# Hybrid attention block with gated branches and a convolutional feed-forward network

A Trainium2 kernel in Tile, and a series of changes to it. Each change is traced through the code, then its result is given.

The kernel normalises its input, runs three attention branches, gates and projects them, and ends with a feed-forward network whose down-projection fills two blocks of 1024 columns. Weights arrive through the sync queue, the scalar engine rounds a high part, the vector engine subtracts it to get a low part, and the tensor engine adds three products per term into PSUM. During the up-projection, `add_on()` is called once per tick to advance the `weight_sums` generators, which store sums of down-projection weights in DRAM. Each letter of `PLANS` then becomes steps: an "e" gives two steps and eight block products for a pair of k-tiles, and an "s" gives four steps and seven products, with activation sums that `forms(p)` puts into `sf` or into pieces of `aT` already used. The final loop prepares weights two steps ahead, issues a step's matmuls, runs what was queued at that step and calls `tick()`, while `keep` holds the loads and vector work in written order.

## The inputs

The reference program's inputs, by name, type and shape:

~~~text
x: float32 [1, 256, 2048]
mem: float32 [1, 256, 2048]
g_mix: float32 [1, 2048]
w_in: float32 [1, 2048, 11270]
b_forget: float32 [1, 6]
g_q_fox: float32 [1, 128]
g_k_fox: float32 [1, 128]
g_mem: float32 [1, 2048]
w_mem_kv: float32 [1, 2048, 1024]
g_q_mem: float32 [1, 128]
g_k_mem: float32 [1, 128]
w_br_fox: float32 [1, 768, 2048]
w_br_sb: float32 [1, 768, 2048]
w_br_mem: float32 [1, 512, 2048]
b_gate: float32 [1, 3, 2048]
w_out: float32 [1, 2048, 2048]
g_ffn: float32 [1, 2048]
w_up: float32 [1, 2048, 11264]
conv_w: float32 [1, 3, 11264]
conv_b: float32 [1, 11264]
w_down: float32 [1, 5632, 2048]
~~~

## The kernel

This version passes the check below. Parts that the changes do not touch are left out, as marked.

~~~python
from collections import deque
from contextlib import ExitStack
import concourse.bass as bass
import concourse.tile as tile
from concourse import mybir
from concourse.masks import make_identity
from concourse._compat import with_exitstack
F32 = mybir.dt.float32
F32R = mybir.dt.float32r
AF = mybir.ActivationFunctionType
ALU = mybir.AluOpType
AX = mybir.AxisListType
P = 128
S = 256
NT = S // P
D = 2048
KT = D // P
HD = 128
N_FOX, N_SB, N_MEM = 6, 6, 4
FOX_W, SB_W, MEM_W = N_FOX * HD, N_SB * HD, N_MEM * HD
D_FF = 5632
FT = D_FF // P
EPS = 1e-6
SCALE = HD ** -0.5
NEG = -3.0e38
C_LOGIT = 3 * FOX_W
C_SB = C_LOGIT + N_FOX
C_MQ = C_SB + 3 * SB_W
C_GATE = C_MQ + MEM_W
PIECE = 1024
WBUFS = 4
SBUFS = 4
BLOCKS = 14
WINDOW = 2
PLANS = ("eeeee" + "se" * 5 + "sse" + "s" + "eee", "e" + "se" * 3 + "sse" * 4 + "see")
AHEAD = 2
GATE_PLANS = (("e" * 8, "esesesee", "esesesee"), ("eeesesee", "esesesee", "esesesee"))
GATE_SEVENS = 3
OUT_PLANS = ("eeesesee", "eeesesee")
OUT_SEVENS = 2
NSEVEN = tuple(plan.count("s") for plan in PLANS)
@with_exitstack
def hybrid_block(
    ctx: ExitStack,
    tc: tile.TileContext,
    x: bass.AP,
# ... lines 47 to 67 left out
):
    nc = tc.nc
    nc.scalar.preload_act_table_set("natural_log_exp_and_others")
    cst = ctx.enter_context(tc.tile_pool(name="cst", bufs=1))
    wp = ctx.enter_context(tc.tile_pool(name="wp", bufs=WBUFS))
    xt_pool = ctx.enter_context(tc.tile_pool(name="xt_pool", bufs=1))
    sm = ctx.enter_context(tc.tile_pool(name="sm", bufs=4))
    idle = cst.tile([P, 384], mybir.dt.bfloat16, name="idle")
    nc.vector.memset(idle, 0.0)
    sm_pad = sm.tile([P, 160], F32, tag="pad", bufs=1, name="sm_pad")
    nc.gpsimd.memset(sm_pad, 0.0)
    ppx = ctx.enter_context(ExitStack())
    pp = ppx.enter_context(tc.tile_pool(name="pp", bufs=8, space=bass.MemoryType.PSUM))
    xrs = ctx.enter_context(ExitStack())
    xrp = xrs.enter_context(tc.tile_pool(name="xrp", bufs=1, side="right", reuse_waits="tile"))
    dram = ctx.enter_context(tc.tile_pool(name="dram", bufs=1, space=bass.MemoryType.DRAM))
    pp2 = []
    def bank(name):
        if pp2:
            return two_banks(name)[:, 0]
        return pp.tile([P, 512], F32, tag="bank", name=name)
    spare = bank("spare")
    def keep_busy(n):
        for _ in range(n):
            tc.keep_in_program_order(
                nc.tensor.matmul(spare[:, :384], lhsT=idle[:, :P], rhs=idle, start=True, stop=True)
            )
    waiting, active, window = deque(), [], [WINDOW]
    def later(gen):
        waiting.append(gen)
    def tick():
        while waiting and len(active) < window[0]:
            active.append([waiting.popleft(), 0])
        for a in list(active):
            if a[1] > 0:
                a[1] -= 1
                continue
            try:
                a[1] = next(a[0]) or 0
            except StopIteration:
                active.remove(a)
    issued = set()
    def until(*names):
        while not issued.issuperset(names):
            yield
    def finish():
        while waiting or active:
            tick()
    pinned, in_order = [True], [False]
    def pin(ins):
        if pinned[0]:
            tc.keep_in_program_order(ins)
    def piece(src, a, n, name):
        raw = wp.tile([P, PIECE], F32, tag="raw", name=f"raw_{name}")
        hi = wp.tile([P, PIECE], F32R, tag="hi", bufs=SBUFS, name=f"hi_{name}")
        lo = wp.tile([P, PIECE], F32R, tag="lo", bufs=SBUFS, name=f"lo_{name}")
        m = a * n
        load = nc.sync.dma_start(raw[:, :m].rearrange("p (a n) -> p a n", a=a), src)
        if pinned[0] or in_order[0]:
            tc.keep_in_program_order(load)
        pin(nc.scalar.copy(hi[:, :m], raw[:, :m]))
        pin(nc.vector.tensor_tensor(lo[:, :m], raw[:, :m], hi[:, :m].bitcast(F32), ALU.subtract))
        return (
            hi[:, :m].rearrange("p (a n) -> p a n", a=a),
            lo[:, :m].rearrange("p (a n) -> p a n", a=a),
        )
    def passes(o, xk, t, wh, wl, first, last):
        xh = xk[:, t * P : (t + 1) * P]
        xl = xk[:, S + t * P : S + (t + 1) * P]
        nc.tensor.matmul(o, lhsT=xh, rhs=wh, start=first, stop=False)
        nc.tensor.matmul(o, lhsT=xl, rhs=wh, start=False, stop=False)
        nc.tensor.matmul(o, lhsT=xh, rhs=wl, start=False, stop=last)
    def product(x_of, w, nk, n0, n, name):
        ps = [bank(f"{name}_{t}") for t in range(NT)]
        wv = w.rearrange("(k p) n -> p k n", p=P)
        for k in range(0, nk, 2):
            a = min(2, nk - k)
            wh, wl = piece(wv[:, k : k + a, n0 : n0 + n], a, n, f"{name}_{k}")
            order = [(j, t) for j in range(a) for t in range(NT)]
            if k + a == nk:
# ... lines 148 to 152 left out
    def split_to(dst, src):
        nc.scalar.copy(dst[:, :S], src)
        nc.vector.tensor_tensor(dst[:, S:], src, dst[:, :S].bitcast(F32), ALU.subtract)
    def transposed(dst, src, g, k, name, between=None):
# ... lines 157 to 172 left out
        if between:
            low(0)
            between()
            high(1)
        else:
            high(1)
            low(0)
        low(1)
    ident = cst.tile([P, P], F32, name="ident")
    make_identity(nc, ident)
    xres = xrp.tile([P, NT, D], F32, name="xres")
    xv = x[0].rearrange("(t p) d -> p t d", p=P)
    mv = mem[0].rearrange("(t p) d -> p t d", p=P)
    memres = xt_pool.tile([P, NT, D], F32, tag="xt", name="memres")
    def load_rows(q, srcs, name):
        n = sum(r for _, r in srcs)
        rows = cst.tile([n, P], F32, name=f"rows_{name}")
        at_row = 0
        for src, r in srcs:
            q.dma_start(rows[at_row : at_row + r, :], src)
            at_row += r
        return rows
    def to_columns(rows, dst, name):
        n = rows.shape[0]
        ps = bank(f"cols_{name}")
        nc.tensor.transpose(ps[:, :n], rows, ident[:n, :n])
        pin(nc.vector.tensor_copy(dst, ps[:, :n]))
    tiles_of = lambda g: g.rearrange("(k p) -> k p", p=P)
    def mem_piece(k):
        pin(nc.sync.dma_start(memres[:, :, k * P : (k + 2) * P], mv[:, :, k * P : (k + 2) * P]))
    rows_mem = load_rows(nc.scalar, [(tiles_of(g_mem[0]), KT)], "mem")
    mem_piece(0)
    bfor = cst.tile([P, N_FOX], F32, name="bfor")
    ones = cst.tile([P, P], F32, name="ones")
    nc.gpsimd.memset(ones, 1.0)
    upto = cst.tile([P, P], F32, name="upto")
    nc.gpsimd.affine_select(
        upto, ones, pattern=[[1, P]], compare_op=ALU.is_ge, fill=0.0, base=0, channel_multiplier=-1
    )
    after = cst.tile([P, P], F32, name="after")
    nc.gpsimd.affine_select(
        after, ones, pattern=[[-1, P]], compare_op=ALU.is_gt, fill=0.0, base=0, channel_multiplier=1
    )
    qscale = cst.tile([P, 1], F32, name="qscale")
    nc.vector.memset(qscale, SCALE)
    keep_busy(7)
    gmem_c = cst.tile([P, KT], F32, name="gmem_c")
    to_columns(rows_mem, gmem_c, "mem")
    gmix_c = cst.tile([P, 2 * KT + 4], F32, name="gmix_c")
# ... lines 222 to 224 left out
    gh = cst.tile([P, 4], F32, name="gh")
    taps = cst.tile([P, 4, 2 * FT], F32, name="taps")
    def constants():
        rows_mix = load_rows(
            nc.gpsimd,
            [(tiles_of(g_mix[0]), KT), (tiles_of(g_ffn[0]), KT)]
            + [(g, 1) for g in (g_q_fox, g_k_fox, g_q_mem, g_k_mem)],
            "mix",
        )
        nc.gpsimd.dma_start(bfor, b_forget[0].partition_broadcast(P))
        taps_rows = block("taps_rows")[: 2 * FT, : 4 * P].rearrange("c (j p) -> c j p", p=P)
        nc.gpsimd.dma_start(taps_rows[:, :3], conv_w[0].rearrange("j (c p) -> c j p", p=P))
        nc.gpsimd.dma_start(taps_rows[:, 3], tiles_of(conv_b[0]))
        yield 3
        to_columns(rows_mix, gmix_c, "mix")
# ... lines 240 to 245 left out
    def rsqrt_mean(dst, ss, n, count, name):
        a = sm.tile([P, 16], F32, tag="nwa", name=f"nwa_{name}")
        t = sm.tile([P, 16], F32, tag="nwt", name=f"nwt_{name}")
        y = sm.tile([P, 16], F32, tag="nwy", name=f"nwy_{name}")
# ... lines 250 to 256 left out
    def square_part(ss, src, n, name):
        for t in range(NT):
            junk = sm.tile([P, 512], F32, tag="junk", bufs=2, name=f"junk_{name}_{t}_{n}")
            tc.keep_in_program_order(
                nc.scalar.activation(
                    junk, src[:, t, n * 512 : (n + 1) * 512], AF.Square, accum_out=ss[:, t, n : n + 1]
                )
            )
    def row_rstd(dst, ss, name):
        tot = sm.tile([P, NT], F32, tag="tot", name=f"tot_{name}")
        nc.vector.tensor_reduce(tot, ss, AX.X, ALU.add)
        rsqrt_mean(dst, tot, NT, D, name)
    rstd = cst.tile([P, NT], F32, name="rstd")
    rstd_m = cst.tile([P, NT], F32, name="rstd_m")
    rstd_f = cst.tile([P, NT], F32, name="rstd_f")
    ssm = cst.tile([P, NT, 4], F32, name="ssm")
    ssx = cst.tile([P, NT, 4], F32, name="ssx")
    ssf = cst.tile([P, NT, 4], F32, name="ssf")
    mix = ctx.enter_context(ExitStack())
    op = mix.enter_context(tc.tile_pool(name="op", bufs=1))
    bp = mix.enter_context(tc.tile_pool(name="bp", bufs=BLOCKS))
    gp = mix.enter_context(tc.tile_pool(name="gp", bufs=4))
    def block(name, dt=F32):
        return bp.tile([P, 1024], dt, tag="blk", name=name)
    def heads_of(b):
        return b.rearrange("p (h s) -> p h s", h=4)
    def rows_of(b):
        return b.rearrange("p (t n) -> p t n", t=NT)
    def plain_heads(ps, rs, name):
        y = rows_of(block(f"y_{name}"))
        for t in range(NT):
            nc.scalar.activation(y[:, t], ps[t], AF.Copy, scale=rs[:, t : t + 1])
        return y
    def norm_heads(ps, rs, name):
        y = plain_heads(ps, rs, name)
        ss = sm.tile([P, NT * 4], F32, tag="hss", name=f"hss_{name}")
        for t in range(NT):
            sq = sm.tile([P, 512], F32, tag="junk", bufs=2, name=f"sq_{name}_{t}")
# ... lines 295 to 298 left out
        r = sm.tile([P, NT * 4], F32, tag="hr", name=f"hr_{name}")
# ... lines 300 to 306 left out
    def heads_T(y, dst, gs, delay, name):
        yield delay
        for pr in range(2):
# ... lines 310 to 317 left out
            if gs[pr] is None:
                nc.vector.tensor_copy(out_v, ps)
            else:
                nc.vector.tensor_scalar(out_v, ps, gs[pr], None, ALU.mult)
            if pr == 0:
                yield
        issued.add(name)
    memT = op.tile([P, KT, 2 * S], F32R, tag="ot", name="memT")
    def x_piece(k):
        pin(nc.sync.dma_start(xres[:, :, k * P : (k + 2) * P], xv[:, :, k * P : (k + 2) * P]))
    def x_squares():
        for j in range(4):
            square_part(ssx, xres, j, "x")
            yield
        row_rstd(rstd, ssx, "x")
    kv = [[bank(f"kv_{c}_{t}") for t in range(NT)] for c in range(2)]
    kvw = w_mem_kv[0].rearrange("(k p) n -> p k n", p=P)
    def kv_part(k, c, wh, wl):
        for t in range(NT):
            passes(kv[c][t], memT[:, k], t, wh, wl, k == 0, k == KT - 1)
    kvp = {}
    def kv_half(k, c):
        wh, wl = piece(kvw[:, k : k + 1, c * 512 : (c + 1) * 512], 1, 512, f"kv{k}_{c}")
        kvp[k, c] = wh[:, 0], wl[:, 0]
    def kv_whole(k):
        wh, wl = piece(kvw[:, k : k + 1, :], 1, 1024, f"kv{k}")
        for c in range(2):
            cols = slice(c * 512, (c + 1) * 512)
            kvp[k, c] = wh[:, 0, cols], wl[:, 0, cols]
# ... lines 347 to 351 left out
    for k in range(KT):
# ... lines 353 to 372 left out
        if k == 9:
            row_rstd(rstd_m, ssm, "m")
            xT = xt_pool.tile([P, KT, 2 * S], F32R, tag="xt", name="xT")
# ... lines 376 to 390 left out
    oT = op.tile([P, N_FOX + N_SB + N_MEM, 2 * S], F32R, tag="ot", name="oT")
    def softmax_rows(dst, src, name):
        nm = sm.tile([P, 1], F32, tag="nm", name=f"nm_{name}")
        nc.vector.tensor_reduce(nm, src, AX.X, ALU.max, negate=True)
        rs = sm.tile([P, 1], F32, tag="rs", name=f"rs_{name}")
        nc.scalar.activation(dst, src, AF.Exp, bias=nm, accum_out=rs)
        nc.vector.reciprocal(rs, rs)
        nc.vector.tensor_scalar(dst, dst, rs, None, ALU.mult)
    def weighted(pT, v, h, oh, o):
        c = slice((h % 4) * HD, (h % 4 + 1) * HD)
        vh = v[h // 4]
        nc.tensor.matmul(o[:, :S], lhsT=vh[:, 0, c], rhs=pT[:, :S], start=True, stop=False)
        nc.tensor.matmul(o[:, P:S], lhsT=vh[:, 1, c], rhs=pT[:, S : S + P], start=False, stop=True)
        split_to(oT[:, oh, :], o[:, :S])
# ... lines 405 to 409 left out
    gxp = gx.enter_context(tc.tile_pool(name="gx", bufs=1, side="right", reuse_waits="tile"))
    rbc = cst.tile([P, S], F32, name="rbc")
    nrstd = cst.tile([P, NT], F32, name="nrstd")
    FS3, FS1, FS2, FS4 = range(4)
    xf = [gxp.tile([P, 4, 2, P], F32R, name=f"xf{p}") for p in range(GATE_SEVENS)]
    def x_forms(p):
        flat = xT[:, 2 * p : 2 * p + 3].rearrange("p k s -> p (k s)").bitcast(F32)
        v = flat[:, :1024].rearrange("p (k l t q) -> p k l t q", k=2, l=2, t=NT)
        d = sm.tile([P, 512], F32, tag="junk", bufs=2, name=f"xd_{p}").rearrange("p (f l q) -> p f l q", f=2, l=2)
# ... lines 419 to 477 left out
    fl = cst.tile([P, NT, N_FOX], F32, name="fl")
# ... lines 479 to 483 left out
    lf = cst.tile([P, NT, N_FOX], F32, name="lf")
    ab = cst.tile([P, NT, N_FOX], F32, name="ab")
    cq = cst.tile([P, NT, N_FOX], F32, name="cq")
# ... lines 487 to 490 left out
    def running_sums():
        yield 2
        cps = bank("cps")
        nc.tensor.matmul(cps[:, :N_FOX], lhsT=upto, rhs=lf[:, 0], start=True, stop=True)
        nc.tensor.matmul(cps[:, 8 : 8 + N_FOX], lhsT=ones, rhs=lf[:, 0], start=True, stop=False)
        nc.tensor.matmul(cps[:, 8 : 8 + N_FOX], lhsT=upto, rhs=lf[:, 1], start=False, stop=True)
        nc.vector.tensor_copy(cq[:, 0], cps[:, :N_FOX])
        nc.vector.tensor_copy(cq[:, 1], cps[:, 8 : 8 + N_FOX])
        issued.add("sums")
    def fox_head(h):
# ... lines 501 to 509 left out
        A = bank(f"fa_{h}")
        B = bank(f"fb_{h}")
# ... lines 512 to 544 left out
    def diagonal(a):
        for c in (0, S):
            nc.gpsimd.affine_select(
                a[:, c : c + P], a[:, c : c + P], pattern=[[1, P]], compare_op=ALU.is_gt,
                fill=0.0, base=0, channel_multiplier=-1,
            )
    def sb_head(h):
# ... lines 552 to 555 left out
        Z = bank(f"z_{h}")
# ... lines 557 to 605 left out
    def load_1k(src, name):
        at = ring[0][turns[0] % len(ring[0])]
        turns[0] += 1
        if at == "w":
            raw = wp.tile([P, PIECE], F32, tag="raw", name=name)
        elif at == "g":
            raw = gxp.tile([P, PIECE], F32, tag="more", name=name)
        else:
            raw = block(name)
        keep(nc.sync.dma_start(raw, src))
        return raw
    def halves(src, name):
        n = src.shape[1]
        hi = wp.tile([P, PIECE], F32R, tag="hi", bufs=SBUFS, name=f"hi_{name}")
        lo = wp.tile([P, PIECE], F32R, tag="lo", bufs=SBUFS, name=f"lo_{name}")
        pin(nc.scalar.copy(hi[:, :n], src))
        pin(nc.vector.tensor_tensor(lo[:, :n], src, hi[:, :n].bitcast(F32), ALU.subtract))
        return [(hi[:, i : i + 512], lo[:, i : i + 512]) for i in range(0, n, 512)]
    def triple(o, a, w, first=False, last=False):
        nc.tensor.matmul(o, lhsT=a[0], rhs=w[0], start=first, stop=False)
        nc.tensor.matmul(o, lhsT=a[1], rhs=w[0], start=False, stop=False)
        nc.tensor.matmul(o, lhsT=a[0], rhs=w[1], start=False, stop=last)
    def x_of(k, t):
        return xT[:, k, t * P : (t + 1) * P], xT[:, k, S + t * P : S + (t + 1) * P]
    def xf_of(p, f):
        return xf[p][:, f, 0], xf[p][:, f, 1]
    def by_eight(p, src, X, name, first, last, A):
        w = {}
        def make(k):
            def prep():
                w[k] = halves(load_1k(src(k), f"raw_{name}_{k}"), f"{name}_{k}")
            return prep
        def use(k):
            def run():
                if first and k == 2 * p:
                    X.extend(bank(f"{name}_x{i}") for i in range(4))
                for t in range(NT):
                    for n in range(2):
                        triple(X[2 * t + n], A(k, t), w[k][n], first and k == 2 * p)
            return run
        def close():
            for t in range(NT):
                for n in range(2):
                    for k in (2 * p, 2 * p + 1):
                        triple(X[2 * t + n], A(k, t), w[k][n], last=k == 2 * p + 1)
        k0, k1 = 2 * p, 2 * p + 1
        return [(make(k0), (lambda: None) if last else use(k0)), (make(k1), close if last else use(k1))]
    def by_seven(p, src, X, Y, name, first, last, A, F):
        k0, k1 = 2 * p, 2 * p + 1
        w, raw = {}, {}
        add = lambda o, i: keep(nc.vector.tensor_tensor(o, o, i, ALU.add))
        def p0():
            raw[0] = load_1k(src(k0), f"raw_{name}_{k0}")
            (w["00"],) = halves(raw[0][:, :512], f"{name}_{k0}")
        def p1():
            raw[1] = load_1k(src(k1), f"raw_{name}_{k1}")
            w["10"], w["11"] = halves(raw[1], f"{name}_{k1}")
            add(raw[0][:, :512], raw[0][:, 512:])
            add(raw[0][:, 512:], raw[1][:, 512:])
            add(raw[1][:, 512:], raw[0][:, :512])
            add(raw[1][:, :512], raw[1][:, 512:])
        def p2():
            w["T1"], w["T3"] = halves(raw[0], f"{name}_{p}t13")
        def p3():
            w["T4"], w["T2"] = halves(raw[1], f"{name}_{p}t42")
        def u0():
            if first:
                Y.extend(bank(f"{name}_y{i}") for i in range(4))
            triple(Y[0], A(k0, 0), w["00"], first, last)
        def u1():
            triple(X[0], A(k1, 0), w["10"])
            triple(X[1], F(p, FS4), w["11"])
        def u2():
            triple(Y[2], F(p, FS1), w["T1"], first, last)
            triple(Y[3], F(p, FS3), w["T3"], first, last)
        def u3():
            triple(Y[1], F(p, FS2), w["T2"], first, last)
            triple(X[2], A(k1, 1), w["T4"])
# ... lines 684 to 686 left out
    def behind(n, do):
        todo_at.setdefault(n, []).append(do)
    def gate_block(nn, b, plan, alone):
        name = f"g{nn}_{b}"
        src = lambda k: wv_in[:, k, C_GATE + b * D + nn * PIECE : C_GATE + b * D + (nn + 1) * PIECE]
        X, Y, bgs, gs = [], [], [], []
        s, ns = 0, plan.count("s")
        straight = list(range(KT // 2 - 1, ns - 1, -1))
        rs = lambda t: rstd[:, t : t + 1]
        nr = lambda t: nrstd[:, t : t + 1]
        stt = lambda o, i, r, c, op: pin(nc.vector.scalar_tensor_tensor(o, i, r, c, ALU.mult, op))
        tt = lambda o, i, c: pin(nc.vector.tensor_tensor(o, i, c, ALU.add))
        def bias():
            for n in range(2):
                n0 = nn * PIECE + n * 512
                bg = gp.tile([P, 512], F32, tag="bg", name=f"bg_{name}_{n}")
                keep(nc.sync.dma_start(bg, b_gate[0, b, n0 : n0 + 512].partition_broadcast(P)))
                bgs.append(bg)
        def gather():
            gs.extend(rows_of(block(f"{name}_{n}")) for n in range(2))
            e, f = (sm.tile([P, 512], F32, tag="junk", bufs=2, name=f"{c}_{name}") for c in "ef")
# ... lines 708 to 718 left out
        def evict():
            if not ns:
                gs.extend(rows_of(block(f"{name}_{n}")) for n in range(2))
            for t in range(NT):
                for n in range(2):
                    stt(gs[n][:, t], X[2 * t + n], rs(t), gs[n][:, t] if ns else bgs[n], ALU.add)
            gates[nn, b] = gs
        def curve(n):
            g = gates[nn, b][n]
            pin(nc.scalar.activation(g, g, AF.Sigmoid))
        for i, c in enumerate(plan):
            if c == "s":
                g_steps.extend(by_seven(s, src, X, Y, name, s == 0, s == ns - 1, x_of, xf_of))
                s += 1
                if s == ns:
                    behind(len(g_steps) - 1, lambda: later(gather()))
            else:
                g_steps.extend(by_eight(straight.pop(0), src, X, name, i == 0, i == len(plan) - 1, x_of))
            if i == 0:
                behind(len(g_steps) - 1, bias)
        assert not straight
        end = len(g_steps) - 1
        behind(end, finish)
        behind(end if alone else end + 1, evict)
        for n in range(2):
            behind(end if alone else end + (5 if ns else 13) + n, lambda n=n: curve(n))
    def run_gates():
        for prep, _ in g_steps[:AHEAD]:
            prep()
        for i, (_, use) in enumerate(g_steps):
            if i + AHEAD < len(g_steps):
                g_steps[i + AHEAD][0]()
            use()
            for f in todo_at.pop(i, []):
                f()
            tick()
        assert not todo_at
        g_steps.clear()
    def first_pin():
        pinned[0] = True
    def more_raws():
        ring[0], turns[0] = "wbwbwbwg", 0
    def merged_fixed(acc, n):
        yield 2
        tps = []
        for pr in range(2):
            mT[2 * n + pr] = block(f"mT_{n}_{pr}", F32R).rearrange("p (j s) -> p j s", j=2)
            tps.append(bank(f"mt_{n}_{pr}"))
            for j in range(2):
                for t in range(NT):
# ... lines 769 to 798 left out
    for nn in range(2):
        for b in range(3):
            gate_block(nn, b, GATE_PLANS[nn][b], b == 2)
            if nn == 0 and b == 0:
                behind(len(g_steps) - 1, first_pin)
                behind(len(g_steps) - 1, more_raws)
        run_gates()
        pinned[0] = False
        if nn == 1:
            gx.close()
            xrs2 = ctx.enter_context(ExitStack())
            xrp2 = xrs2.enter_context(tc.tile_pool(name="xrp2", bufs=1, side="right", reuse_waits="tile"))
            xres = xrp2.tile([P, NT, D], F32, name="xagain")
            again = [slice(n * 512, (n + 1) * 512) for n in range(4)]
        for n in range(2 * nn, 2 * nn + 2):
            n0 = n * 512
            gate = [gates[nn, b][n % 2] for b in range(3)]
            acc = rows_of(block(f"acc_{n}"))
            for i, (w, k0, nk, b) in enumerate(branches):
                if nn == 1 and again:
                    c = again.pop(0)
                    nc.gpsimd.dma_start(xres[:, :, c], xv[:, :, c])
                if n == 2 and 0 < i <= OUT_SEVENS:
                    m_forms(i - 1)
                ps = product(lambda k: oT[:, k0 + k], w[0], nk, n0, 512, f"b{n}_{b}")
                for t in range(NT):
                    g = gate[b]
                    if i == 0:
                        nc.vector.tensor_tensor(acc[:, t], g[:, t], ps[t], ALU.mult)
                    else:
                        nc.vector.tensor_tensor(g[:, t], g[:, t], ps[t], ALU.mult)
                        nc.vector.tensor_tensor(acc[:, t], acc[:, t], g[:, t], ALU.add)
            later(merged_T(acc, n) if n % 2 == 0 else merged_fixed(acc, n))
    hT = xt_pool.tile([P, KT, 2 * S], F32R, tag="xt", name="hT")
    rb = sm.tile([P, 512], F32, tag="junk", bufs=2, name="rb")[:, :S].rearrange("p (t s) -> p t s", t=NT)
# ... lines 834 to 849 left out
    xkeep = [dram.tile([P, NT, 512], F32, name=f"xkeep{n}") for n in range(4)]
    wv_out = w_out[0].rearrange("(k p) n -> p k n", p=P)
    def m_of(k, t):
        a = mT[k // 2][:, k % 2]
        return a[:, t * P : (t + 1) * P], a[:, S + t * P : S + (t + 1) * P]
    def mf_of(p, f):
        return mf[p][:, f, 0], mf[p][:, f, 1]
    def out_block(nn, plan):
        name = f"o{nn}"
        src = lambda k: wv_out[:, k, nn * PIECE : (nn + 1) * PIECE]
        X, Y = [], []
        s, ns = 0, plan.count("s")
        straight = list(range(ns, KT // 2))
        xr = lambda t, n: xres[:, t, nn * PIECE + n * 512 : nn * PIECE + (n + 1) * 512]
        tt = lambda o, a, b, op=ALU.add: keep(nc.vector.tensor_tensor(o, a, b, op))
        e, f = [], []
        def part(j):
            if j == 0:
                e.append(sm.tile([P, 512], F32, tag="junk", bufs=2, name=f"e_{name}"))
                f.append(sm.tile([P, 512], F32, tag="junk", bufs=2, name=f"f_{name}"))
                keep(nc.scalar.copy(e[0], Y[0]))
                tt(xr(0, 0), xr(0, 0), Y[0])
                tt(e[0], e[0], Y[1])
            elif j == 1:
                tt(f[0], e[0], Y[2])
                tt(e[0], e[0], Y[3])
                tt(xr(0, 1), xr(0, 1), f[0], ALU.subtract)
            else:
                tt(xr(1, 0), xr(1, 0), e[0])
                tt(e[0], e[0], Y[2])
                tt(xr(1, 1), xr(1, 1), e[0], ALU.subtract)
        def results():
            for n in range(2):
                for t in range(NT):
                    tt(xr(t, n), xr(t, n), X[2 * t + n])
            for n in range(2 * nn, 2 * nn + 2):
                nc.gpsimd.dma_start(xkeep[n], xres[:, :, n * 512 : (n + 1) * 512])
                later(hidden_T(n))
        for i, c in enumerate(plan):
            if c == "s":
                g_steps.extend(by_seven(s, src, X, Y, name, s == 0, s == ns - 1, m_of, mf_of))
                s += 1
                if s == ns:
                    for j in range(3):
                        behind(len(g_steps) - 1 + j, lambda j=j: part(j))
            else:
                g_steps.extend(by_eight(straight.pop(0), src, X, name, i == 0, i == len(plan) - 1, m_of))
        assert not straight
        behind(len(g_steps) - 1 if nn else len(g_steps), results)
    ring[0], turns[0] = "wbwbwbw", 0
    for nn in range(2):
# ... lines 901 to 907 left out
    pp2.append(pp2x.enter_context(tc.tile_pool(name="pp2", bufs=4, space=bass.MemoryType.PSUM, reuse_waits="tile")))
    def two_banks(name):
        return pp2[0].tile([P, 2, 512], F32, tag="pair", name=name)
    ff = ctx.enter_context(tc.tile_pool(name="ff", bufs=1, reuse_waits="tile"))
    aT = ff.tile([P, FT, 2 * S], F32R, name="aT")
    side = ctx.enter_context(ExitStack())
    uv = ctx.enter_context(ExitStack())
    upv = w_up[0].rearrange("(k p) n -> p k n", p=P)
    dv = w_down[0].rearrange("(k p) n -> p k n", p=P)
    cps, ys = [], {}
    def conv_pool():
        assert not waiting and not active
        xrs2.close()
        sp = side.enter_context(tc.tile_pool(name="sp", bufs=2, reuse_waits="tile"))
        cp = uv.enter_context(tc.tile_pool(name="cp", bufs=4, side="right", reuse_waits="tile"))
        us = [cp.tile([P, 2, S + 2], F32, bufs=1, name=f"u{i}") for i in range(2)]
        for u in us:
            nc.vector.memset(u[:, :, 0:2], 0.0)
        cps.extend((cp, us, sp))
    def scratch(name):
        return sm.tile([P, 512], F32, tag="junk", bufs=2, name=name).rearrange("p (i s) -> p i s", i=2)
    def conv(ps, f, s):
        cp, us, _ = cps
        u = us[f // 2 % 2]
        taps_of = lambda j, i: taps[:, j, s * FT + f + i : s * FT + f + i + 1]
        tail = f >= FT - 4 and s == 1
        cr = scratch(f"cr_{f}_{s}")
        nc.scalar.copy(cr, ps[:, :, S:])
# ... lines 936 to 939 left out
        y = cp.tile([P, 2, S], F32, tag="y", name=f"y_{f}_{s}")
# ... lines 941 to 949 left out
        if s == 0:
            nc.scalar.activation(y, y, AF.Silu)
            ys[f] = y
        else:
            g = ys.pop(f)
            nc.vector.tensor_tensor(g, g, y, ALU.mult)
            if tail:
# ... lines 957 to 961 left out
            nc.vector.tensor_tensor(a[:, :, S:], g, a[:, :, :S].bitcast(F32), ALU.subtract)
            ended.append(f)
    ended = []
    made = {}
    asked = [(0, p) for p in range(NSEVEN[0])] + [(1, p) for p in range(NSEVEN[1])]
    def weight_sums(nb, p):
        n0 = nb * PIECE
        r = [
            cps[2].tile([P, 2, 512], F32, tag=f"r{j}", bufs=1 + j, name=f"r{j}_{nb}_{p}") for j in range(2)
        ]
        for j, n in ((0, 1), (0, 0), (1, 1), (1, 0)):
            tc.keep_in_program_order(
                nc.sync.dma_start(r[j][:, n], dv[:, 2 * p + j, n0 + n * 512 : n0 + (n + 1) * 512])
            )
            yield 1
        yield 1
        add = lambda o, i: tc.keep_in_program_order(nc.vector.tensor_tensor(o, o, i, ALU.add))
        add(r[0][:, 0], r[0][:, 1])
        yield 1
        add(r[1][:, 1], r[0][:, 0])
        add(r[1][:, 0], r[1][:, 1])
        T = dram.tile([P, PIECE], F32, name=f"T_{nb}_{p}")
        made[nb, p] = T
        yield 2
        nc.gpsimd.dma_start(T, r[1].rearrange("p b n -> p (b n)"))
    adding = []
    def add_on():
        for a in list(adding):
            if a[1] > 1:
                a[1] -= 1
                continue
            try:
                a[1] = next(a[0])
            except StopIteration:
                adding.remove(a)
    for f0 in range(0, FT, 4):
        for s in range(2):
            pairs = [two_banks(f"u{f0 + i}_{s}") for i in (0, 2)]
            c0 = s * D_FF + f0 * P
            if asked and f0 // 2 + s > 0:
                adding.append([weight_sums(*asked.pop(0)), 0])
            for k in range(0, KT, 2):
                hi, lo = piece(upv[:, k : k + 2, c0 : c0 + 512], 2, 512, f"u{f0}_{s}_{k}")
                for j in range(2):
                    first, last = k + j == 0, k + j == KT - 1
                    for i, part in ((0, hi), (1, hi), (0, lo), (1, lo), (2, hi), (3, hi), (2, lo), (3, lo)):
                        ps = pairs[i // 2][:, i % 2]
                        c = slice(i * P, (i + 1) * P)
                        if part is hi:
                            nc.tensor.matmul(ps, lhsT=hi[:, j, c], rhs=hT[:, k + j, :], start=first, stop=False)
                        else:
                            nc.tensor.matmul(ps[:, :S], lhsT=lo[:, j, c], rhs=hT[:, k + j, :S], start=False, stop=last)
                add_on()
                tick()
            if not cps:
                conv_pool()
            for i in (0, 2):
                later(conv(pairs[i // 2], f0 + i, s))
    assert not asked
    while adding:
        add_on()
    dn = []
    def down_pool():
        if not dn:
            assert len(cps) == 3 and len(ended) == FT // 2
            uv.close()
            side.close()
            dn.append(ctx.enter_context(tc.tile_pool(name="dn", bufs=4, side="right", reuse_waits="tile")))
        return dn[0]
# ... lines 1031 to 1033 left out
    sf = xt_pool.tile([P, 10, 3, 2, P], F32R, tag="xt", name="sf")
    def pieces_at(p):
        return aT[:, 2 * p : 2 * p + 2]
    def pieces_of(p):
        return pieces_at(p).rearrange("p k (l t q) -> p k l t q", l=2, t=NT)
    def form_of(p, f):
        if f == FS4:
            return pieces_of(p)[:, 0, :, 1]
        if p < 10:
            return sf[:, p, f]
        return pieces_at(31 - p).rearrange("p k (f l q) -> p (k f) l q", f=2, l=2)[:, f]
    def forms(p):
        flat = aT[:, 2 * p : 2 * p + 3].rearrange("p k s -> p (k s)").bitcast(F32)
        v = flat[:, :1024].rearrange("p (k l t q) -> p k l t q", k=2, l=2, t=NT)
        d = sm.tile([P, 512], F32, tag="junk", bufs=2, name=f"fd_{p}").rearrange("p (f l q) -> p f l q", f=2, l=2)
        r = down_pool().tile([P, 512], F32, tag="fr", bufs=1, name=f"fr_{p}").rearrange("p (f q) -> p f q", f=4)
        g = rbc.rearrange("p (k q) -> p k q", k=2)
        two = flat[:, : 2 * 640].rearrange("p (a b) -> p a b", b=640)[:, :, :512]
        two = two.rearrange("p a (l t q) -> p a l t q", l=2, t=NT)[:, :, :, 0]
        tt = nc.vector.tensor_tensor
        keep(tt(d, two, v[:, 0, :, 1].unsqueeze(1).to_broadcast([P, 2, 2, P]), ALU.subtract))
        keep(tt(g, v[:, :, 0, 0], v[:, :, 1, 0], ALU.add))
        keep(tt(r[:, :2], d[:, :, 0], d[:, :, 1], ALU.add))
        keep(nc.vector.scalar_tensor_tensor(r[:, FS2], r[:, FS1], -1.0, g[:, 0], ALU.mult, ALU.subtract))
        keep(tt(r[:, FS4], r[:, FS2], g[:, 1], ALU.add))
        yield
        to = sf[:, p] if p < 10 else form_of(p, slice(0, 3))
        last = form_of(p, FS4)
        keep(nc.scalar.copy(to[:, :, 0], r[:, :3]))
        keep(nc.scalar.copy(last[:, 0], r[:, FS4]))
        yield
        keep(tt(to[:, :, 1], r[:, :3], to[:, :, 0].bitcast(F32), ALU.subtract))
        keep(tt(last[:, 1], r[:, FS4], last[:, 0].bitcast(F32), ALU.subtract))
    turn = [0]
    def buffer(name):
        turn[0] += 1
        if turn[0] > 10 and turn[0] % 3 == 0:
            return down_pool().tile([P, PIECE], F32, tag="more", bufs=2, name=name)
        return wp.tile([P, PIECE], F32, tag="raw", name=name)
    def load(src, name):
        raw = buffer(f"raw_{name}")
        keep(nc.sync.dma_start(raw, src))
        return raw
    def parts(src, name):
        n = src.shape[1]
        hi = wp.tile([P, PIECE], F32R, tag="hi", bufs=SBUFS, name=f"hi_{name}")
        lo = wp.tile([P, PIECE], F32R, tag="lo", bufs=SBUFS, name=f"lo_{name}")
        keep(nc.scalar.copy(hi[:, :n], src))
        keep(nc.vector.tensor_tensor(lo[:, :n], src, hi[:, :n].bitcast(F32), ALU.subtract))
        return [(hi[:, i : i + 512], lo[:, i : i + 512]) for i in range(0, n, 512)]
    def three(o, ah, al, w, first=False, last=False):
        nc.tensor.matmul(o, lhsT=ah, rhs=w[0], start=first, stop=False)
        nc.tensor.matmul(o, lhsT=al, rhs=w[0], start=False, stop=False)
        nc.tensor.matmul(o, lhsT=ah, rhs=w[1], start=False, stop=last)
    def a_of(k, t):
        a = aT[:, k]
        return a[:, t * P : (t + 1) * P], a[:, S + t * P : S + (t + 1) * P]
    def f_of(p, f):
        to = form_of(p, f)
        return to[:, 0], to[:, 1]
    steps = []
    def eight(p, n0, X, first, last):
        w = {}
        def make(k):
            def prep():
                w[k] = parts(load(dv[:, k, n0 : n0 + PIECE], f"d{n0}_{k}"), f"d{n0}_{k}")
            return prep
        def use(k):
            def run():
                for t in range(NT):
                    for n in range(2):
                        three(X()[t][n], *a_of(k, t), w[k][n], first and k == 2 * p)
            return run
        def close():
            for t in range(NT):
                for n in range(2):
                    for k in (2 * p, 2 * p + 1):
                        three(X()[t][n], *a_of(k, t), w[k][n], last=k == 2 * p + 1)
        k0, k1 = 2 * p, 2 * p + 1
        steps.append((make(k0), (lambda: None) if last else use(k0)))
        steps.append((make(k1), close if last else use(k1)))
    def seven(p, n0, X, Y, first, last):
        k0, k1 = 2 * p, 2 * p + 1
        name = f"{n0}_{p}"
        w, raw = {}, {}
        def p0():
            raw[0] = load(dv[:, k0, n0 : n0 + PIECE], f"s{n0}_{k0}")
            (w["00"],) = parts(raw[0][:, :512], f"s{n0}_{k0}")
        def p1():
            raw[1] = load(dv[:, k1, n0 : n0 + PIECE], f"s{n0}_{k1}")
            w["10"], w["11"] = parts(raw[1], f"s{n0}_{k1}")
        def p2():
            raw[2] = load(made[n0 // PIECE, p], f"t{name}")
            raw[3] = down_pool().tile([P, PIECE], F32, tag="t13", bufs=2, name=f"t13_{name}")
            keep(nc.vector.tensor_tensor(raw[3][:, :512], raw[0][:, :512], raw[0][:, 512:], ALU.add))
            keep(nc.vector.tensor_tensor(raw[3][:, 512:], raw[0][:, 512:], raw[1][:, 512:], ALU.add))
            w["T4"], w["T2"] = parts(raw[2], f"t42_{name}")
        def p3():
            w["T1"], w["T3"] = parts(raw[3], f"t13_{name}")
        def u0():
            three(Y()[0], *a_of(k0, 0), w["00"], first, last)
        def u1():
            three(X()[0][0], *a_of(k1, 0), w["10"])
            three(X()[0][1], *f_of(p, FS4), w["11"])
        def u2():
            three(Y()[1], *f_of(p, FS2), w["T2"], first, last)
            three(X()[1][0], *a_of(k1, 1), w["T4"])
        def u3():
            three(Y()[2], *f_of(p, FS1), w["T1"], first, last)
            three(Y()[3], *f_of(p, FS3), w["T3"], first, last)
        steps.extend(((p0, u0), (p1, u1), (p2, u2), (p3, u3)))
    xrows = {}
    def residual(nb):
        for t in range(NT):
            for n in range(2):
                xrows[nb, t, n] = down_pool().tile([P, 512], F32, tag="xr", name=f"xr_{nb}_{t}_{n}")
                nc.gpsimd.dma_start(xrows[nb, t, n], xkeep[2 * nb + n][:, t])
    def gather(nb, Y):
        yield 2
        xr = lambda t, n: xrows[nb, t, n]
        e, f = (sm.tile([P, 512], F32, tag="junk", bufs=2, name=f"{c}_{nb}") for c in "ef")
# ... lines 1155 to 1167 left out
    def start(nb):
# ... lines 1169 to 1171 left out
        else:
            pp2x.close()
            pp3 = ctx.enter_context(tc.tile_pool(name="pp3", bufs=8, space=bass.MemoryType.PSUM, reuse_waits="tile"))
            b = [pp3.tile([P, 512], F32, tag="bank", name=f"d{nb}_{i}") for i in range(8)]
# ... lines 1176 to 1178 left out
    def results(nb):
        for t in range(NT):
            for n in range(2):
                parts_ = 2 if (nb, t, n) == (1, 1, 1) else 1
                for i in range(parts_):
                    w = 512 // parts_
                    oc = slice(i * w, (i + 1) * w)
                    xc = slice(nb * PIECE + n * 512 + i * w, nb * PIECE + n * 512 + (i + 1) * w)
                    xr = xrows[nb, t, n][:, oc]
                    keep(nc.vector.tensor_tensor(xr, xr, banks[nb][0][t][n][:, oc], ALU.add))
                    (nc.scalar if nb else nc.gpsimd).dma_start(ov[:, t, xc], xr)
    formed = 0
    after_step = {}
    def at(n, do):
        after_step.setdefault(n, []).append(do)
    for nb, plan in enumerate(PLANS):
        n0 = nb * PIECE
        ns, s = plan.count("s"), 0
        X, Y = (lambda nb=nb: banks[nb][0]), (lambda nb=nb: banks[nb][1])
        straight = list(range(FT // 2 - 1, ns - 1, -1)) if nb else list(range(ns, FT // 2))
        n_done = 0
        if nb == 0:
            at(-1, lambda: start(0))
        for i, c in enumerate(plan):
            if c == "s":
                seven(s, n0, X, Y, s == 0, s == ns - 1)
                s += 1
                if s == ns:
                    at(len(steps) - 1, lambda nb=nb: later(gather(nb, banks[nb][1])))
            else:
                eight(straight.pop(0), n0, X, i == 0, i == len(plan) - 1)
                n_done += 1
                if n_done == 4:
                    at(len(steps) - 1, lambda nb=nb: residual(nb))
                if formed < ns and n_done >= 4 - 2 * nb:
                    at(len(steps) - 2, lambda p=formed: later(forms(p)))
                    formed += 1
        assert s == ns and not straight and formed >= ns
        at(len(steps) - 1, finish)
        at(len(steps) - 1, lambda nb=nb: results(nb))
        if nb == 0:
            at(len(steps) - 1, lambda: start(1))
    window[0] = 4
    for f in after_step.pop(-1):
        f()
    for prep, _ in steps[:AHEAD]:
        prep()
    for i, (_, use) in enumerate(steps):
        if i + AHEAD < len(steps):
            steps[i + AHEAD][0]()
        use()
        todo = after_step.pop(i, [])
        for f in todo:
            f()
        tick()
    finish()
_INS = [
# ... lines 1236 to 1238 left out
_OUTS = [((1, 256, 2048), 'float32')]
def kernel(**inputs):
# ... lines 1241 to 1247 left out
    for name in _INS:
        a = _np.ascontiguousarray(inputs[name])
        arrays[f"in_{name}_dram"] = a
        args.append(nc.dram_tensor(f"in_{name}_dram", a.shape, _mybir.dt.from_np(a.dtype), kind="ExternalInput").ap())
    for i, (shape, dtype) in enumerate(_OUTS):
        dt = _mybir.dt.from_np(_np.dtype(dtype))
        args.append(nc.dram_tensor(f"out_{i}_dram", shape, dt, kind="ExternalOutput").ap())
    with _tile.TileContext(nc) as tc:
        hybrid_block(tc, *args)
    r = _run(nc, [arrays], core_ids=[0])
    got = tuple(r.results[0][f"out_{i}_dram"] for i in range(len(_OUTS)))
    return got[0]
~~~

## The check

Each version is built for the chip and then run in the instruction-level simulator with its race detector on. The run must end, and the outputs must be finite and agree with the reference within bounds. A version can fail by a data race (a PSUM bank conflict among them), a semaphore race, a deadlock, NaN or inf, wrong values, a read of memory that it has not written, or a refusal by the build. The simulator fills memory that was never written with NaN and refuses most reads of bytes that still belong to an earlier tile. Tile gives a tile its slot at its first write; tiles of one tag take their slots in the order in which the code first writes them, while other ready work may be reordered; a deadlock over slots is found when the kernel is built.

## Change 1, to the kernel above

This one passes the check and is taken as given; some later changes start from it.

~~~diff
--- before.py
+++ after.py
@@ -32,7 +32,8 @@
 SBUFS = 4
 BLOCKS = 14
 WINDOW = 2
-PLANS = ("eeeee" + "se" * 5 + "sse" + "s" + "eee", "e" + "se" * 3 + "sse" * 4 + "see")
+PLANS = ("eeeee" + "se" * 2 + "sse" * 3 + "s" + "eee", "e" + "sse" * 4 + "ssse" + "sssee")
+ALL_FOUR = {(0, p) for p in range(9)} | {(1, p) for p in range(9, 14)}
 AHEAD = 2
 GATE_PLANS = (("e" * 8, "esesesee", "esesesee"), ("eeesesee", "esesesee", "esesesee"))
 GATE_SEVENS = 3
@@ -969,22 +970,26 @@
         r = [
             cps[2].tile([P, 2, 512], F32, tag=f"r{j}", bufs=1 + j, name=f"r{j}_{nb}_{p}") for j in range(2)
         ]
-        for j, n in ((0, 1), (0, 0), (1, 1), (1, 0)):
+        for j, n in ((1, 1), (1, 0), (0, 1), (0, 0)):
             tc.keep_in_program_order(
                 nc.sync.dma_start(r[j][:, n], dv[:, 2 * p + j, n0 + n * 512 : n0 + (n + 1) * 512])
             )
             yield 1
         yield 1
         add = lambda o, i: tc.keep_in_program_order(nc.vector.tensor_tensor(o, o, i, ALU.add))
+        four = (nb, p) in ALL_FOUR
         add(r[0][:, 0], r[0][:, 1])
+        if four:
+            add(r[0][:, 1], r[1][:, 1])
         yield 1
         add(r[1][:, 1], r[0][:, 0])
         add(r[1][:, 0], r[1][:, 1])
-        T = dram.tile([P, PIECE], F32, name=f"T_{nb}_{p}")
-        made[nb, p] = T
-        yield 2
-        nc.gpsimd.dma_start(T, r[1].rearrange("p b n -> p (b n)"))
-    adding = []
+        made[nb, p] = [dram.tile([P, PIECE], F32, name=f"T{j}_{nb}_{p}") for j in range(1 + four)]
+        if four:
+            nc.gpsimd.dma_start(made[nb, p][1], r[0].rearrange("p b n -> p (b n)"))
+        yield 1
+        nc.gpsimd.dma_start(made[nb, p][0], r[1].rearrange("p b n -> p (b n)"))
+    adding, n_ticks = [], [0]
     def add_on():
         for a in list(adding):
             if a[1] > 1:
@@ -1011,6 +1016,9 @@
                             nc.tensor.matmul(ps, lhsT=hi[:, j, c], rhs=hT[:, k + j, :], start=first, stop=False)
                         else:
                             nc.tensor.matmul(ps[:, :S], lhsT=lo[:, j, c], rhs=hT[:, k + j, :S], start=False, stop=last)
+                n_ticks[0] += 1
+                if asked and n_ticks[0] > 8 and n_ticks[0] % 7 == 2:
+                    adding.append([weight_sums(*asked.pop(0)), 0])
                 add_on()
                 tick()
             if not cps:
@@ -1072,7 +1080,7 @@
         return wp.tile([P, PIECE], F32, tag="raw", name=name)
     def load(src, name):
         raw = buffer(f"raw_{name}")
-        keep(nc.sync.dma_start(raw, src))
+        keep(nc.sync.dma_start(raw[:, : src.shape[1]], src))
         return raw
     def parts(src, name):
         n = src.shape[1]
@@ -1116,17 +1124,22 @@
         k0, k1 = 2 * p, 2 * p + 1
         name = f"{n0}_{p}"
         w, raw = {}, {}
+        four = (n0 // PIECE, p) in ALL_FOUR
         def p0():
-            raw[0] = load(dv[:, k0, n0 : n0 + PIECE], f"s{n0}_{k0}")
+            n = 512 if four else PIECE
+            raw[0] = load(dv[:, k0, n0 : n0 + n], f"s{n0}_{k0}")
             (w["00"],) = parts(raw[0][:, :512], f"s{n0}_{k0}")
         def p1():
             raw[1] = load(dv[:, k1, n0 : n0 + PIECE], f"s{n0}_{k1}")
             w["10"], w["11"] = parts(raw[1], f"s{n0}_{k1}")
         def p2():
-            raw[2] = load(made[n0 // PIECE, p], f"t{name}")
+            raw[2] = load(made[n0 // PIECE, p][0], f"t{name}")
             raw[3] = down_pool().tile([P, PIECE], F32, tag="t13", bufs=2, name=f"t13_{name}")
-            keep(nc.vector.tensor_tensor(raw[3][:, :512], raw[0][:, :512], raw[0][:, 512:], ALU.add))
-            keep(nc.vector.tensor_tensor(raw[3][:, 512:], raw[0][:, 512:], raw[1][:, 512:], ALU.add))
+            if four:
+                keep(nc.sync.dma_start(raw[3], made[n0 // PIECE, p][1]))
+            else:
+                keep(nc.vector.tensor_tensor(raw[3][:, :512], raw[0][:, :512], raw[0][:, 512:], ALU.add))
+                keep(nc.vector.tensor_tensor(raw[3][:, 512:], raw[0][:, 512:], raw[1][:, 512:], ALU.add))
             w["T4"], w["T2"] = parts(raw[2], f"t42_{name}")
         def p3():
             w["T1"], w["T3"] = parts(raw[3], f"t13_{name}")
@@ -1210,7 +1223,11 @@
                 n_done += 1
                 if n_done == 4:
                     at(len(steps) - 1, lambda nb=nb: residual(nb))
-                if formed < ns and n_done >= 4 - 2 * nb:
+                if nb == 0 and n_done == 4:
+                    for p in range(ns):
+                        at(len(steps) - 2 + 5 * p, lambda p=p: later(forms(p)))
+                    formed = ns
+                elif nb == 1 and formed < ns and n_done >= 2:
                     at(len(steps) - 2, lambda p=formed: later(forms(p)))
                     formed += 1
         assert s == ns and not straight and formed >= ns
~~~

## Change 2, on top of change 1

~~~diff
--- before.py
+++ after.py
@@ -33,8 +33,9 @@
 BLOCKS = 14
 WINDOW = 2
 PLANS = ("eeeee" + "se" * 2 + "sse" * 3 + "s" + "eee", "e" + "sse" * 4 + "ssse" + "sssee")
-ALL_FOUR = {(0, p) for p in range(9)} | {(1, p) for p in range(9, 14)}
+ALL_FOUR = {(0, 0), (0, 1), (0, 2), (0, 3)} | {(1, p) for p in range(5, 14)}
 AHEAD = 2
+FORMS = ((0, 0, 0, 1, 2, 2, 1), (0, 1))
 GATE_PLANS = (("e" * 8, "esesesee", "esesesee"), ("eeesesee", "esesesee", "esesesee"))
 GATE_SEVENS = 3
 OUT_PLANS = ("eeesesee", "eeesesee")
@@ -1003,8 +1004,6 @@
         for s in range(2):
             pairs = [two_banks(f"u{f0 + i}_{s}") for i in (0, 2)]
             c0 = s * D_FF + f0 * P
-            if asked and f0 // 2 + s > 0:
-                adding.append([weight_sums(*asked.pop(0)), 0])
             for k in range(0, KT, 2):
                 hi, lo = piece(upv[:, k : k + 2, c0 : c0 + 512], 2, 512, f"u{f0}_{s}_{k}")
                 for j in range(2):
@@ -1223,13 +1222,10 @@
                 n_done += 1
                 if n_done == 4:
                     at(len(steps) - 1, lambda nb=nb: residual(nb))
-                if nb == 0 and n_done == 4:
-                    for p in range(ns):
-                        at(len(steps) - 2 + 5 * p, lambda p=p: later(forms(p)))
-                    formed = ns
-                elif nb == 1 and formed < ns and n_done >= 2:
-                    at(len(steps) - 2, lambda p=formed: later(forms(p)))
-                    formed += 1
+                for _ in range(FORMS[nb][min(n_done, len(FORMS[nb])) - 1]):
+                    if formed < ns:
+                        at(len(steps) - 2, lambda p=formed: later(forms(p)))
+                        formed += 1
         assert s == ns and not straight and formed >= ns
         at(len(steps) - 1, finish)
         at(len(steps) - 1, lambda nb=nb: results(nb))
~~~

The change alters `ALL_FOUR`, queues `weight_sums` only from the seven-tick condition, and takes the number of `forms` queued at each "e" from a `FORMS` table. Two things are to be checked: whether `asked` is emptied with `r0` free at each new first write, and whether the single `fr` slot can pass between `forms` queued at the same step under the pinned order.

`asked` holds 9 + 14 = 23 entries. The up loop makes 22 blocks of 8 ticks, and `n_ticks[0] % 7 == 2` above 8 is true at 9, 16, and so on to 170, which is 24 times. A `weight_sums` that starts at tick s first writes `r0` at s + 2 and last names it at s + 6. The next one first writes it at s + 9, so `asked` empties and each new first write of `r0` is written after the last use of the earlier one.

`FORMS[0]` gives 2 at the fifth "e", so `forms(1)` and `forms(2)` are both queued at step 8. `window[0] = 4` admits both, and one `tick()` runs the first stage of each. `forms(1)` takes the only `fr` slot. Then `forms(2)` issues `keep(tt(r[:, :2], d[:, :, 0], d[:, :, 1], ALU.add))` on the vector engine, which needs that slot.

The slot frees after `forms(1)` reads it in its third stage, `keep(tt(to[:, :, 1], r[:, :3], to[:, :, 0].bitcast(F32), ALU.subtract))`, two ticks later. That read is on the vector engine too, pinned behind the waiting write. The write needs the read and the read stands behind the write, so the build deadlocks.

Verdict: it deadlocks.

Result: the version deadlocked.

~~~text
DeadlockException: Deadlock detected!
Tile xr_1_0_0_13060 (needed by I-13061, InstDMACopy from kernel.py::1162) is waiting for a slot of tag 'xr' of pool 'dn' (bufs=4); all of that tag's slots are held by xr_0_0_0_11744, xr_0_0_1_11746, xr_0_1_0_11748, xr_0_1_1_11750.
Tile fr_2_11782 (needed by I-11785, InstTensorTensor from kernel.py::1063) is waiting for a slot of tag 'fr' of pool 'dn' (bufs=1); all of that tag's slots are held by fr_1_11775.
Tile raw_t0_1_11913 (needed by I-11914, InstDMACopy from kernel.py::1082) is waiting for a slot of tag 'more' of pool 'dn' (bufs=2); all of that tag's slots are held by raw_d0_29_11847, raw_s0_1_11788.
If the tiles on a line above must be live at the same time, raise bufs= for their tag or give some of them another tag.
  line 1268, in kernel: with _tile.TileContext(nc) as tc:
~~~

## Change 3, on top of change 1

~~~diff
--- before.py
+++ after.py
@@ -32,8 +32,8 @@
 SBUFS = 4
 BLOCKS = 14
 WINDOW = 2
-PLANS = ("eeeee" + "se" * 2 + "sse" * 3 + "s" + "eee", "e" + "sse" * 4 + "ssse" + "sssee")
-ALL_FOUR = {(0, p) for p in range(9)} | {(1, p) for p in range(9, 14)}
+PLANS = ("eeeee" + "se" * 2 + "sse" * 3 + "s" + "eee", "e" + "sse" * 7)
+ALL_FOUR = {(0, 0), (0, 1), (0, 2), (0, 3)} | {(1, p) for p in range(9)}
 AHEAD = 2
 GATE_PLANS = (("e" * 8, "esesesee", "esesesee"), ("eeesesee", "esesesee", "esesesee"))
 GATE_SEVENS = 3
@@ -1003,8 +1003,6 @@
         for s in range(2):
             pairs = [two_banks(f"u{f0 + i}_{s}") for i in (0, 2)]
             c0 = s * D_FF + f0 * P
-            if asked and f0 // 2 + s > 0:
-                adding.append([weight_sums(*asked.pop(0)), 0])
             for k in range(0, KT, 2):
                 hi, lo = piece(upv[:, k : k + 2, c0 : c0 + 512], 2, 512, f"u{f0}_{s}_{k}")
                 for j in range(2):
@@ -1223,11 +1221,7 @@
                 n_done += 1
                 if n_done == 4:
                     at(len(steps) - 1, lambda nb=nb: residual(nb))
-                if nb == 0 and n_done == 4:
-                    for p in range(ns):
-                        at(len(steps) - 2 + 5 * p, lambda p=p: later(forms(p)))
-                    formed = ns
-                elif nb == 1 and formed < ns and n_done >= 2:
+                if formed < ns and n_done >= 4 - 2 * nb:
                     at(len(steps) - 2, lambda p=formed: later(forms(p)))
                     formed += 1
         assert s == ns and not straight and formed >= ns
~~~

The change rearranges the second plan, alters `ALL_FOUR`, queues `weight_sums` only from the seven-tick condition, and queues one `forms` per "e" in both plans. Two things are to be checked: whether every `forms(p)` in the first plan has written `sf` before `seven(p)` reads it, and whether the seven-tick condition empties `asked` with `r0` free at each new first write.

An "e" adds two steps and an "s" four. In the first plan the fourth to ninth "e" start at steps 6, 8, 14, 20, 30 and 40, and each queues one `forms`, numbers 0 to 5. `seven(0)` to `seven(5)` start at 10, 16, 22, 26, 32 and 36. `forms(4)` runs its three stages in ticks 30 to 32, before `u1` at step 33.

`seven(5)` runs `u2` at step 38. There `three(Y()[1], *f_of(p, FS2), w["T2"], first, last)` reads `sf[:, 5]`, and `forms(5)` is queued only at step 40. `sf` shares the single "xt" slot with `hT`, so those bytes are still `hT`'s and the read is refused; a chip would multiply stale activations. `u1` at step 37 already takes an unformed `FS4`, but from written `aT` bytes, so that wrong operand is not refused.

`asked` has 23 entries against 24 matching ticks, 9 to 170. `r0` is in use from s + 2 to s + 6 and is next written at s + 9, so that place holds.

Verdict: it reads memory that it has not written, or goes out of bounds.

Result: the version read memory that it had not written, or went out of bounds.

~~~text
RuntimeError: Attempt to read data for sbuf tensor sf_11535 (id: 1870) accessed memory that's potentially conflicting with
  - hT_5805 (line 833, id: 993)
~~~

## Change 4, on top of change 1

~~~diff
--- before.py
+++ after.py
@@ -1003,8 +1003,6 @@
         for s in range(2):
             pairs = [two_banks(f"u{f0 + i}_{s}") for i in (0, 2)]
             c0 = s * D_FF + f0 * P
-            if asked and f0 // 2 + s > 0:
-                adding.append([weight_sums(*asked.pop(0)), 0])
             for k in range(0, KT, 2):
                 hi, lo = piece(upv[:, k : k + 2, c0 : c0 + 512], 2, 512, f"u{f0}_{s}_{k}")
                 for j in range(2):
@@ -1223,11 +1221,7 @@
                 n_done += 1
                 if n_done == 4:
                     at(len(steps) - 1, lambda nb=nb: residual(nb))
-                if nb == 0 and n_done == 4:
-                    for p in range(ns):
-                        at(len(steps) - 2 + 5 * p, lambda p=p: later(forms(p)))
-                    formed = ns
-                elif nb == 1 and formed < ns and n_done >= 2:
+                if formed < ns and n_done >= 4 - 3 * nb:
                     at(len(steps) - 2, lambda p=formed: later(forms(p)))
                     formed += 1
         assert s == ns and not straight and formed >= ns
~~~

The change queues `weight_sums` only from the seven-tick condition and queues one `forms` per "e", from the fourth in the first plan and the first in the second. Two things are to be checked: whether `forms(10)` and later overwrite `aT` pieces only after `eight` has read them, and whether every `forms(p)` of the first plan is written before `seven(p)` reads it.

The second plan starts at step 62. Its `eight` calls take pairs 21, 20, 19 and 18 at steps 62, 72, 82 and 92. One `forms` per "e" puts `forms(9)` at step 62 and `forms(10)` to `forms(13)` at 72, 82, 92 and 102. `pieces_at(31 - p)` sends those four to pairs 21, 20, 19 and 18, each nine or more steps after the `eight` matmuls that read the pair. That place holds.

In the first plan the fourth "e" starts at step 6, and the following ones at 8, 14, 20, 30 and 40. The sixth of these queues `forms(5)`, at step 40. The two letters before that "e" are `seven(4)` at 32 to 35 and `seven(5)` at 36 to 39. `u2` of `seven(5)`, step 38, passes `*f_of(p, FS2)` to the tensor engine, and `form_of` returns `sf[:, p, f]` for p = 5.

`sf` got the one "xt" slot when `forms(0)` wrote row 0, and nothing has written row 5. Its bytes are the old `hT`, so the simulator refuses the read, and a chip would use stale data. The unformed `FS4` read by `u1` at step 37 lies in written `aT` and is only a wrong operand.

Verdict: it reads memory that it has not written, or goes out of bounds.

Result: the version read memory that it had not written, or went out of bounds.

~~~text
RuntimeError: Attempt to read data for sbuf tensor sf_11538 (id: 1870) accessed memory that's potentially conflicting with
  - hT_5805 (line 833, id: 993)
~~~

## Change 5, on top of change 1

This one passes the check and is taken as given; later changes start from it.

~~~diff
--- before.py
+++ after.py
@@ -32,8 +32,8 @@
 SBUFS = 4
 BLOCKS = 14
 WINDOW = 2
-PLANS = ("eeeee" + "se" * 2 + "sse" * 3 + "s" + "eee", "e" + "sse" * 4 + "ssse" + "sssee")
-ALL_FOUR = {(0, p) for p in range(9)} | {(1, p) for p in range(9, 14)}
+PLANS = ("eeeee" + "se" * 5 + "sse" + "s" + "eee", "e" + "sse" * 4 + "ssse" + "sssee")
+ALL_FOUR = {(1, p) for p in range(4, 14)}
 AHEAD = 2
 GATE_PLANS = (("e" * 8, "esesesee", "esesesee"), ("eeesesee", "esesesee", "esesesee"))
 GATE_SEVENS = 3
@@ -1223,11 +1223,7 @@
                 n_done += 1
                 if n_done == 4:
                     at(len(steps) - 1, lambda nb=nb: residual(nb))
-                if nb == 0 and n_done == 4:
-                    for p in range(ns):
-                        at(len(steps) - 2 + 5 * p, lambda p=p: later(forms(p)))
-                    formed = ns
-                elif nb == 1 and formed < ns and n_done >= 2:
+                if formed < ns and n_done >= 4 - 3 * nb:
                     at(len(steps) - 2, lambda p=formed: later(forms(p)))
                     formed += 1
         assert s == ns and not straight and formed >= ns
~~~

## Change 6, on top of change 5

~~~diff
--- before.py
+++ after.py
@@ -1003,8 +1003,6 @@
         for s in range(2):
             pairs = [two_banks(f"u{f0 + i}_{s}") for i in (0, 2)]
             c0 = s * D_FF + f0 * P
-            if asked and f0 // 2 + s > 0:
-                adding.append([weight_sums(*asked.pop(0)), 0])
             for k in range(0, KT, 2):
                 hi, lo = piece(upv[:, k : k + 2, c0 : c0 + 512], 2, 512, f"u{f0}_{s}_{k}")
                 for j in range(2):
@@ -1223,7 +1221,7 @@
                 n_done += 1
                 if n_done == 4:
                     at(len(steps) - 1, lambda nb=nb: residual(nb))
-                if formed < ns and n_done >= 4 - 3 * nb:
+                if formed < ns and n_done >= 4 - 2 * nb:
                     at(len(steps) - 2, lambda p=formed: later(forms(p)))
                     formed += 1
         assert s == ns and not straight and formed >= ns
~~~

The change removes the once-per-block queueing of `weight_sums`, leaving the seven-tick condition, and starts the second plan's `forms` at its second "e" instead of its first. Two things are to be checked: whether the seven-tick condition empties `asked` before the assert, with `r0` free at each new first write, and whether every `forms(p)` of the second plan is written before `seven(p)` reads it.

`asked` holds 8 + 14 = 22 entries. The seven-tick condition is true at ticks 9, 16, 23 and so on, so the last entry is popped at 9 + 21 * 7 = 156 of 176 and the assert holds. Each `weight_sums` holds `r0` from its third call to its seventh, ticks s + 2 to s + 6, and the next first write is at s + 9. In written order the last use comes before the next first write each time.

The first plan forms 0 to 7 and fills steps 0 to 59. In the second, the second to seventh "e" start at 70, 80, 90, 100, 114 and 128, and queue `forms(8)` to `forms(13)`. `seven(8)` to `seven(13)` start at 102, 106, 110, 116, 120 and 124. Numbers 8 to 12 are in time; `forms(13)` is queued at 128, after `seven(13)` has ended at 127.

`form_of(13, f)` names `pieces_at(18)`, which still holds the activations that `eight` read at steps 90 and 91, and `FS4` is the plain piece of pair 13. All of it is written memory, so no read is refused. `u1`, `u2` and `u3` multiply the wrong operands into `X()[0][1]` and `Y()[1]` to `Y()[3]`, and the second block of columns comes out wrong.

Verdict: it gives wrong values.

Result: the version gave wrong values.

~~~text
output 0 (1, 256, 2048): relative error 3.025e-01 (under 2e-2 is asked for); farthest at (0, 154, 1497): 59.09288787841797 for -17.14630126953125
~~~
